# A change to a kernel

A Trainium2 kernel in raw Bass. Each change is traced through the code before it is run; then its result is given, and at the end why.

## The inputs

From the reference program:

~~~python
D_MODEL = 1024
BATCH = 1
SEQ = 512
DEPTH = 2
CHUNK = 64
N_META = 16
Q_BLOCK = 128
N_MIXERS = 3
NEG_INF = -1e30
REL_BUCKETS = 32
REL_MAX_DIST = 128
REL_HEADS = 16
D_FF = 2816
A_HEADS = 8
A_HD = 64
A_VD = 2 * A_HD
B_HEADS = 16
B_Q_RANK = 256
B_KV_RANK = 256
B_VD = 64
IDX_HEADS = 8
IDX_DIM = 64
TOPK_MAX = 256
C_Q_HEADS = 16
C_KV_HEADS = 2
C_GROUP = C_Q_HEADS // C_KV_HEADS
C_HD = 64
WINDOW = 128
WINDOW_CHUNKS = -(-WINDOW // CHUNK)
C_BEHIND = WINDOW_CHUNKS * CHUNK
DEPTH_2 = 1
HEAD_DIM = 64
ATTN_PATTERNS = ((128, 1), (512, 4), (2048, 16))
N_PATTERNS = 3
HEADS_PER_PATTERN = 4
N_ATTN_HEADS = N_PATTERNS * HEADS_PER_PATTERN
ATTN_WIDTH = N_ATTN_HEADS * HEAD_DIM
ATTN_OUT_WIDTH = HEADS_PER_PATTERN * HEAD_DIM
N_KEYS = ATTN_PATTERNS[0][0] // ATTN_PATTERNS[0][1] + 1
REL_MAX_DIST_2 = 2048
SSM_GROUP = 16
SSM_STATE = 64
SSM_WIDTH = 512
SSM_GROUPS = SSM_WIDTH // SSM_GROUP
DT_MIN = 1e-3
DT_MAX = 1e-1
MEM_LEN = 256
XATTN_HEADS = 4
XATTN_HEAD_DIM = 128
def setup_inputs(seed=0):
    out = dict(first_inputs(seed))
    for name, value in second_inputs(seed + 1).items():
        if name != "x":
            out[name + "_2"] = value
    return out
def setup_inputs(seed=0):
    import zlib
    import numpy as np
    out = dict(_drawn_inputs(seed))
    spreads = {}
    factors = {'a_lambda': 3.415,
     'b_q_norm': 8.0,
     'ffn1_norm_2': 8.0,
     'mix_norm_2': 8.0,
     'ssm_a_re_2': 64.0,
     'ssm_a_im_2': 35.472,
     'ssm_log_dt_2': 41.12,
     'ssm_b_re_2': 52.808,
     'ssm_b_im_2': 50.616,
     'ssm_c_re_2': 51.896,
     'ssm_c_im_2': 50.04,
     'mem_norm_2': 8.0,
     'ffn2_norm_2': 24.288,
     'final_norm_2': 7.944,
     'rel_table_2': 3.618}
    for name, (base, spread) in spreads.items():
        noise = np.random.default_rng([zlib.crc32(name.encode()), seed]).standard_normal(out[name].shape)
        drawn = base * np.exp(spread * noise) if base else spread * noise
        out[name] = __import__('jax').numpy.asarray(drawn.astype(out[name].dtype))
    for name, factor in factors.items():
        out[name] = (out[name] * factor).astype(out[name].dtype)
    return out
~~~

## The kernel

This version passes the check below. Parts that the changes do not touch are left out, as marked.

~~~python
import math
from contextlib import ExitStack
import numpy as np
import concourse.bass as bass
from concourse import mybir
F32 = mybir.dt.float32
F32R = mybir.dt.float32r
I32 = mybir.dt.int32
ALU = mybir.AluOpType
ACT = mybir.ActivationFunctionType
AX = mybir.AxisListType
P = 128
D = 1024
KC = D // P
META = 16
SEQ = 512
TOK = META + SEQ
# ... lines 18 to 21 left out
BUCKETS = 32
QT = SEQ // P
A_HEADS = 8
# ... lines 25 to 38 left out
BIAS_LEN = TOK + P - 1
D0, D1 = 2 * SEQ - 1, 2 * P - 1
DIL_LEN = D0 + 2 * D1
FFN_SEMS = (
    "w0 w1 f0 f1 f2 f3 f4 f5 rounded split x_hi x_lo squared sq_on summed rooted up_mm up_free up_gate "
    "up_silu up_prod g_hi g_lo dn_mm dn_h")
STAGE_SEMS = {
    "c_": (
        "loaded filled vec_mm vec_ev zeroed moved"),
    "fa_": FFN_SEMS,
    "a_": (
# ... lines 50 to 56 stand in the diff
    "bl_": (
        "there_g there_i there_cq there_kv there_q sq_a sq_d summed rooted normed idx_mm cq_mm kv_mm took "
        "gained kidx_sum q_sums kv_sum kidx_root q_mean q_root kv_root weighed kidx_on ckv_on qidx_mm"),
    "l_": (
        "q_mm q_ev squared added_sq ssq_mm i_mm relued i_added v_mm v_ev u_mean u_root scored logits expd "
# ... lines 62 to 64 left out
    "s_": (
        "c_in w0 w1 w2 w3 rounded split x_hi x_lo sq_a summed rooted normed chunk_mm u_ready b_wid c_wid b_turned "
        "c_turned b_taken c_taken shape tn0 tn1 rotated bu_mm scanned y_mm y_pre gated"),
    "d_": (
        "c_bd c_mem w0 w1 w2 w3 rounded split m_hi m_lo m_sq m_part m_mm m_root m_on proj_mm ev_a "
# ... lines 70 to 80 left out
def build(nc, x_t, meta_t, mem_t, bias_onehot, dil_onehot, rel_bias, dil_table, gains, wi, wo, w_out,
# ... lines 82 to 84 left out
    with top:
        def sb(ctx, name, shape, dt=F32):
            return ctx.enter_context(nc.sbuf_tensor(name, shape, dt))
# ... lines 88 to 96 left out
        def sems(ctx, tag):
            hold, got = armed.pop(tag)
            ctx.callback(hold.close)
            return got
# ... lines 101 to 104 left out
        acc = top.enter_context(nc.psum_tensor("acc", [P, 8, 512], F32))
        h = sb(top, "h", [P, KC, TOK])
        ident = sb(top, "ident", [P, P])
# ... lines 108 to 131 left out
        with ExitStack() as st:
# ... lines 133 to 138 left out
            loaded, filled, vec_mm, vec_ev, zeroed, moved = sems(st, "c_")
# ... lines 140 to 199 left out
        def ffn_stage(tag, at, n, parts, following, beside=(), ahead=None):
            pieces = split_tokens(n)
# ... lines 202 to 204 left out
            UP, DN = KC * 2 * P, HF * P
            LOADS, SLOT_LOADS = FC + 2 * KC, HF + KC
            FIRST = (4, 2)
            EXTRA = sum(FIRST) - 2
            last_part = len(parts) - 1
            with ExitStack() as st:
                xh = sb(st, tag + "xh", [P, KC, n], F32R)
                xl = sb(st, tag + "xl", [P, KC, n], F32R)
# ... lines 213 to 215 left out
                wh = sb(st, tag + "wh", [P, 2, UP], F32R)
                wl = sb(st, tag + "wl", [P, 2, UP], F32R)
# ... lines 218 to 242 left out
                with nc.Block() as block:
# ... lines 244 to 362 left out
                    def _(act):
# ... lines 364 to 379 left out
                        def root(p):
                            act.wait_ge(summed, 1 + p + 1)
                            act.activation(folded(rstd[:, :], n), acc[:, up_base(p, 1) + 2:up_base(p, 1) + 2 + np_, 0:wide],
                                           ACT.Sqrt, scale=1.0 / D, bias=eps_t[:, :]).then_inc(rooted, 1)
# ... lines 384 to 434 left out
                    def _(dve):
                        def split_weights(b, n_, done):
                            dve.wait_ge(rounded, done)
                            dve.tensor_tensor(wl[:, b, 0:n_], raw[:, b, 0:n_], wh[:, b, 0:n_].bitcast(F32),
                                              ALU.subtract).then_inc(split, 1)
# ... lines 440 to 494 left out
                        for p in range(len(parts)):
                            dve.wait_ge(rooted, 1 + p + 1)
# ... lines 497 to 533 left out
        BIAS0 = META + (QT - 1) * P
# ... lines 535 to 538 left out
        def diff_stage():
            REAL = range(1, QT + 1)
            HD3, CH = 3 * A_HEADS, KC * P
            NW = HD3 + KC
            RING = 4
            with ExitStack() as st:
                xh = sb(st, "a_xh", [P, KC, TOK], F32R)
                xl = sb(st, "a_xl", [P, KC, TOK], F32R)
                raw = sb(st, "a_raw", [P, RING, CH])
                wh = sb(st, "a_wh", [P, RING, CH], F32R)
                wl = sb(st, "a_wl", [P, RING, CH], F32R)
# ... lines 550 to 554 left out
                vm = sb(st, "a_vm", [META, A_HEADS, P])
# ... lines 556 to 561 left out
                qkm = sb(st, "a_qkm", [P, 2, A_HEADS, META])
                lgm = sb(st, "a_lgm", [META, 2, A_HEADS, META])
                pdm = sb(st, "a_pdm", [META, A_HEADS * META])
                mxm = sb(st, "a_mxm", [META, 2, A_HEADS])
                rm = sb(st, "a_rm", [META, 2, A_HEADS])
                ptmm = sb(st, "a_ptmm", [META, A_HEADS * META])
                om = sb(st, "a_om", [P, 2, A_HEADS * META])
# ... lines 569 to 574 left out
                lam_dot = sb(st, "a_lam_dot", [P, 2])
                lam_exp = sb(st, "a_lam_exp", [P, 2])
                nlam = sb(st, "a_nlam", [P, 1])
                g_qk = sb(st, "a_g_qk", [P, 2])
                g_sub = sb(st, "a_g_sub", [P, 1])
# ... lines 580 to 592 stand in the diff
                    return 4 * n + t
                def bias_at(t):
                    return BIAS0 - t * P + P - META
                with nc.Block() as block:
                    @block.sync
                    def _(sp):
                        def weights(c):
                            if c < HD3:
                                src = a_qkv[c // 3].rearrange("p (k s n) -> p k s n", k=KC, s=3)[:, :, c % 3, :]
                                to = raw[:, c % RING, :].rearrange("p (k n) -> p k n", k=KC)
                            else:
                                src, to = w_out[0, c - HD3], raw[:, c % RING, :]
# ... lines 605 to 612 left out
                        for c in range(RING, NW):
# ... lines 614 to 617 left out
                    def _(pool):
                        def split_weights(c):
                            pool.wait_ge(rounded, 1 + c + 1)
                            pool.tensor_tensor(wl[:, c % RING, :], raw[:, c % RING, :],
                                               wh[:, c % RING, :].bitcast(F32), ALU.subtract).then_inc(split, 1)
                        for c in range(2):
                            split_weights(c)
                        for k in range(1, KC, 2):
# ... lines 626 to 632 stand in the diff
                    def _(pe):
                        def product(c, b, to, first=False):
                            a, n = pieces[b]
                            for k in range(KC):
                                if first:
                                    pe.wait_ge((x_lo_d, x_lo_p)[k % 2], 1 + k // 2 + 1)
                                ks = slice(k * P, k * P + P)
                                for x, part in ((wh, xh), (wh, xl), (wl, xh)):
                                    last = pe.matmul(to, x[:, c % RING, ks], part[:, k, a:a + n],
                                                     start=k == 0 and x is wh and part is xh,
                                                     stop=k == KC - 1 and x is wl)
                            return last
                        def projected(n, s, halves=(0, 1)):
                            c = 3 * n + s
                            pe.wait_ge(split, 1 + c + 1)
                            for b in halves:
                                last = product(c, b, acc[:, b, 0:wide], first=c == 0 and b == 0)
                            if halves[-1] == 1:
                                last.then_inc(proj_mm, 1)
                        def sums(n):
                            pe.wait_ge(ev_q, 1 + 2 * n + 2)
                            if n >= 2:
                                pe.wait_ge(o_sq, 1 + n - 1)
                                pe.wait_ge(o_root, 1 + n - 1)
                            for s in range(2):
                                pe.matmul(acc[:, N_BANK + s, :], ones64[:, :], sq[:, s, META:], start=True, stop=True)
                            pe.matmul(acc[:, O_BANK, 256:256 + 2 * META], ones64[:, :], sq[:, :, 0:META],
                                      start=True, stop=True).then_inc(summed, 1)
                        def turn_values(n):
                            pe.wait_ge(ev_v, 1 + n + 1)
                            pe.transpose(acc[0:META, 1, 0:P], vt[:, 0:META], ident[:, :])
                            for j in range(QT):
                                last = pe.transpose(acc[:, 0, j * P:(j + 1) * P],
                                                    vt[:, META + j * P:META + (j + 1) * P], ident[:, :])
                            last.then_inc(v_turn, 1)
                        def scores(n, t):
# ... lines 669 to 671 left out
                            def one(m, to, at, first, end):
                                ms = slice(64 * m, 64 * m + 64)
# ... lines 674 to 681 left out
                        def turn(n, t):
                            s = t % 2
                            pe.wait_ge(weighed, 1 + step(n, t))
                            if n or t > 1:
                                pe.wait_ge(pt_there, 1 + step(n, t) - 1)
# ... lines 687 to 692 left out
                        def outputs(n):
                            pe.wait_ge(pt_there, 1 + step(n, QT))
                            pe.matmul(acc[:, O_BANK, :], vm[:, n, :], ptm[:, :], start=True, stop=False)
                            for j in range(QT):
                                last = pe.matmul(acc[:, O_BANK, j * P:], v[:, n % 2, j * P:(j + 1) * P],
                                                 pt[:, j, j * P:], start=False, stop=j == QT - 1)
                            last.then_inc(pv_mm, 1)
                        def out_sum(n):
                            pe.wait_ge(o_sq, 1 + n + 1)
                            pe.wait_ge(rooted, 1 + min(n + 2, A_HEADS))
                            pe.matmul(acc[:, N_BANK, :], ones[:, :], ow[:, 0, META:], start=True,
                                      stop=True).then_inc(o_sum, 1)
                        pe.wait_ge(sq_a, 2)
                        for b, (a, n) in enumerate(pieces):
                            last = pe.matmul(acc[:, 2 + b, 0:n], ones[:, :], sq[:, 0, a:a + n], start=False, stop=True)
                        last.then_inc(nsum, 1)
                        projected(0, 0)
                        pe.wait_ge(ev_q, 1 + 1)
                        projected(0, 1)
# ... lines 712 to 797 stand in the diff
                        def round_weights(c):
                            act.wait_ge(there[c % RING], 1 + 16 * (c // RING + 1))
                            act.activation(wh[:, c % RING, :], raw[:, c % RING, :], ACT.Copy).then_inc(rounded, 1)
                        def take_product(n, s):
                            c = 3 * n + s
                            act.wait_ge(proj_mm, 1 + c + 1)
                            src = acc[:, 0:2, 0:wide]
                            if s < 2:
                                if n:
                                    act.wait_ge(qk_on, 1 + n)
                                act.activation(folded(sq[:, s, :], TOK), src, ACT.Square)
                                act.activation(folded(qk[:, n % 2, s, :], TOK), src, ACT.Copy).then_inc(ev_q, 1)
# ... lines 810 to 813 left out
                        def root(n):
                            act.wait_ge(summed, 1 + n + 1)
                            act.activation(sq[:, :, META:], acc[:, N_BANK:N_BANK + 2, :], ACT.Sqrt, scale=1.0 / 64, bias=eps_t[:, :])
                            act.activation(sq[:, :, 0:META], acc[:, O_BANK, 256:256 + 2 * META].rearrange(
                                "p (s t) -> p s t", s=2), ACT.Sqrt, scale=1.0 / 64, bias=eps_t[:, :]).then_inc(rooted, 1)
                        def natural_values(n):
                            act.wait_ge(v_turn, 1 + n + 1)
                            act.activation(vm[:, n, :], acc[0:META, 1, 0:P], ACT.Copy)
                            act.activation(v[:, n % 2, :], acc[:, 0, :], ACT.Copy).then_inc(v_nat, 1)
                        def exps(n, t):
                            s, keys = t % 2, META + t * P
                            act.wait_ge(logits, 1 + step(n, t))
                            for m in range(2):
                                last = act.activation(lg[:, s, m, 0:keys], lg[:, s, m, 0:keys], ACT.Exp, scale=-1.0,
                                                      bias=nmx[:, s, m:m + 1], accum_out=den[:, s, m:m + 1])
                            last.then_inc(expd, 1)
                        def spread(n, t):
                            act.wait_ge(turned, 1 + step(n, t))
# ... lines 832 to 838 left out
                        def take_output(n):
                            act.wait_ge(pv_mm, 1 + n + 1)
                            if n:
                                act.wait_ge(o_on, 1 + n)
                            act.activation(ow[:, 0, META:], acc[:, O_BANK, :], ACT.Square)
                            act.activation(o[:, n, META:], acc[:, O_BANK, :], ACT.Copy).then_inc(o_sq, 1)
                        def out_root(n):
                            act.wait_ge(o_sum, 1 + n + 1)
                            act.activation(ow[:, 1, META:], acc[:, N_BANK, :], ACT.Sqrt, scale=1.0 / P,
                                           bias=eps_t[:, :]).then_inc(o_root, 1)
                        def round_output(k):
                            act.wait_ge(o_on, 1 + k + 1)
                            act.activation(xh[:, k, META:], o[:, k, META:], ACT.Copy).then_inc(oh, 1)
                        act.activation(sq[:, 0, :], h[:, KC - 1, :], ACT.Square).then_inc(sq_a, 1)
                        act.wait_ge(nsum, 2)
                        act.activation(folded(ow[:, 0, :], TOK), acc[:, 2:4, 0:wide], ACT.Sqrt,
                                       scale=1.0 / D, bias=eps_t[:, :]).then_inc(nroot, 1)
                        round_weights(0)
                        for k in range(KC):
# ... lines 858 to 860 left out
                            act.activation(xh[:, k, :], lg[:, 0, k % 2, :], ACT.Copy).then_inc(x_hi, 1)
                        for c in range(2, RING):
                            round_weights(c)
                        act.wait_ge(c_dot, 2)
                        act.activation(lam_exp[:, :], lam_dot[:, :], ACT.Exp).then_inc(c_exp, 1)
                        take_product(0, 0)
                        take_product(0, 1)
# ... lines 868 to 916 stand in the diff
                                round_weights(HD3 + c + RING)
                    @block.vector
                    def _(dve):
                        def logit(n, t):
# ... lines 921 to 923 left out
                            dve.wait_ge(scored, 1 + step(n, max(t, 2)))
                            for m in range(2):
                                dve.tensor_tensor_reduce(lg[:, s, m, lo:keys], acc[:, S_BANK + m, at0:at0 + keys - lo],
                                                         bias[:, m, n, y0 + lo:y0 + keys], -1.0, 3e38, ALU.add, ALU.min,
# ... lines 928 to 934 left out
                            if t == QT:
                                dve.drain()
                                dve.tensor_tensor(nmx[:, s, :], nmx[:, s, :], nm4[:, :], ALU.min).then_inc(logits, 1)
                            else:
                                dve.drain()
                                dve.sem_inc(logits, 1)
                        def weigh(n, t):
                            s, keys = t % 2, META + t * P
                            dve.wait_ge(expd, 1 + step(n, t))
# ... lines 944 to 946 left out
                            if step(n, t) > 2:
                                dve.wait_ge(turned, 1 + step(n, t) - 2)
# ... lines 949 to 953 left out
                        def norm_heads(n):
                            dve.wait_ge(rooted, 1 + n + 1)
# ... lines 956 to 961 left out
                            dve.tensor_copy(qkm[:, :, n, :], qk[:, n % 2, :, 0:META]).then_inc(qk_on, 1)
                        def norm_output(n):
                            dve.wait_ge(o_root, 1 + n + 1)
                            dve.reciprocal(ow[:, 1, META:], ow[:, 1, META:])
                            dve.drain()
                            dve.scalar_tensor_tensor(o[:, n, META:], o[:, n, META:], g_sub[:, :], ow[:, 1, META:],
                                                     ALU.mult, ALU.mult).then_inc(o_on, 1)
# ... lines 969 to 975 stand in the diff
                        for k in range(KC):
                            if k >= 2:
                                dve.wait_ge((x_lo_d, x_lo_p)[k % 2], 1 + (k - 2) // 2 + 1)
                            dve.scalar_tensor_tensor(lg[:, 0, k % 2, :], h[:, k, :], gain[:, 1, k:k + 1], ow[:, 0, :],
                                                     ALU.mult, ALU.mult).then_inc(normed, 1)
                            if k % 2 == 0:
                                dve.wait_ge(x_hi, 1 + k + 1)
                                dve.tensor_tensor(xl[:, k, :], lg[:, 0, 0, :], xh[:, k, :].bitcast(F32),
                                                  ALU.subtract).then_inc(x_lo_d, 1)
# ... lines 985 to 991 left out
                        dve.scalar_tensor_tensor(nlam[:, :], lam_exp[:, 1:2], -LAMBDA_INIT, lam_exp[:, 0:1],
                                                 ALU.add, ALU.subtract)
                        dve.wait_ge(c_bw, 17)
                        dve.memset(bw[0:CHUNK, :, TOK - CHUNK:TOK], MASKED)
                        dve.drain()
                        norm_heads(0)
# ... lines 998 to 1011 stand in the diff
                                dve.drain()
                                dve.tensor_tensor(lgm[:, :, :, :], lgm[:, :, :, :], mxm[:, :, :].unsqueeze(3).to_broadcast(
                                    [META, 2, A_HEADS, META]), ALU.subtract).then_inc(m_logits, 1)
                            weigh(n, 1)
                            weigh(n, 2)
                            if not ahead:
                                dve.wait_ge(m_expd, 2)
                                dve.tensor_reduce(rm[:, :, :], lgm[:, :, :, :], AX.X, ALU.add)
# ... lines 1020 to 1024 left out
                                dve.tensor_tensor(lgm[:, :, :, :], lgm[:, :, :, :], rm[:, :, :].unsqueeze(3).to_broadcast(
                                    [META, 2, A_HEADS, META]), ALU.mult)
                                dve.drain()
                                dve.tensor_tensor(pdm[:, :], lgm[:, 0, :, :].rearrange("p h t -> p (h t)"),
                                                  lgm[:, 1, :, :].rearrange("p h t -> p (h t)"),
                                                  ALU.add).then_inc(m_weighed, 1)
                            logit(n, 3)
                            weigh(n, 3)
                            logit(n, 4)
# ... lines 1034 to 1052 stand in the diff
                                              folded(h[:, c, :], TOK), ALU.add).then_inc(added, 1)
        IDX_COLS = 4 * SEQ + TOK
        EARLY = IDX_COLS + 4 * TOK + 6 * SEQ + 2 * SEQ + 3 * 2 * RANK
        def early_parts(early):
            at, parts = 0, []
            for cols, shape, names in ((4 * SEQ, "p (c t) -> p c t", {"c": 4}), (TOK, None, {}),
# ... lines 1059 to 1062 left out
                part = early[:, at:at + cols]
                parts.append(part.rearrange(shape, **names) if shape else part)
                at += cols
            return parts
        def dsa_stage():
            with ExitStack() as st:
# ... lines 1069 to 1079 left out
                c_bw, uq0, uq1, uq2, uv_there = sems(st, "b_")
# ... lines 1081 to 1085 left out
        def latents(st, ckv, g_lat, widx, eps_q, uv, bw, c_bw, early, uq_there, uv_there):
# ... lines 1087 to 1099 left out
            (there_g, there_i, there_cq, there_kv, there_q, sq_a, sq_d, summed, rooted, normed, idx_mm, cq_mm,
             kv_mm, took, gained, kidx_sum, q_sums, kv_sum, kidx_root, q_mean, q_root, kv_root, weighed, kidx_on, ckv_on,
             qidx_mm) = sems(st, "bl_")
            pieces = split_tokens(TOK)
# ... lines 1104 to 1108 left out
            with nc.Block() as block:
# ... lines 1110 to 1121 left out
                def _(pe):
# ... lines 1123 to 1152 left out
                    pe.wait_ge(rooted, 2)
# ... lines 1154 to 1246 left out
        def latent_heads(st, ckv, vals, valm, g_lat, widx, eps_q, mb, mix, uv, bw, c_bw, early, uq_there, uv_there):
# ... lines 1248 to 1255 left out
            WIDTHS = [keys for _, _, keys, _ in REAL_TILES]
            LG_HEAD = sum(WIDTHS)
# ... lines 1258 to 1289 left out
            def lg_of(g):
                hd, t = STEPS_[g]
                at = LG_HEAD * (hd % 2) + sum(WIDTHS[:t])
                return early[:, at:at + WIDTHS[t]]
            with nc.Block() as block:
# ... lines 1295 to 1315 left out
                def _(pe):
# ... lines 1317 to 1326 left out
                    def sums(hd):
                        pe.wait_ge(added_sq, 1 + hd + 1)
                        for t in range(NT):
                            last = pe.matmul(acc[:, 7, B_HEADS * t + hd:B_HEADS * t + hd + 1], sq_sum[:, hd % 2, t * P:(t + 1) * P],
                                             ones[:, 0:1], start=True, stop=True)
                        last.then_inc(ssq_mm, 1)
                    def index_scores(n):
                        i, hd, a, b = jobs[n]
                        hs = slice(64 * (hd % 2), 64 * (hd % 2) + 64)
# ... lines 1336 to 1339 left out
                    def values(n):
                        j, half = v_jobs[n]
                        rows, at = (META, 0) if j < 0 else (P, META + j * P)
# ... lines 1343 to 1349 left out
                    def scores(g):
# ... lines 1351 to 1359 left out
                    def turn(g):
# ... lines 1361 to 1373 left out
                    def outputs(hd):
                        u = hd % 2
                        hs = slice(hd * 64, hd * 64 + 64)
                        pe.wait_ge(pt_ready, 1 + NT * (hd + 1))
                        pe.matmul(acc[0:64, O_BANK, :], valm[:, hs], ptm[0:META, u, :], start=True, stop=False)
                        for j in range(QT):
                            last = pe.matmul(acc[0:64, O_BANK, j * P:], vals[:, j, hs], pt[:, u, j, j * P:],
                                             start=False, stop=j == QT - 1)
                        last.then_inc(pv_mm, 1)
# ... lines 1383 to 1416 left out
                def _(act):
# ... lines 1418 to 1442 left out
                    def exps(g):
                        lg = lg_of(g)
                        act.wait_ge(logits, 1 + g + 1)
                        act.activation(lg, lg, ACT.Exp, scale=-1.0, bias=nmx[:, g % 8:g % 8 + 1],
                                       accum_out=den[:, g % 8:g % 8 + 1]).then_inc(expd, 1)
                    def spread(g):
# ... lines 1449 to 1542 left out
        MIX_RING, READY = 4, 3
        def mixer_stage(tables):
            with ExitStack() as st:
# ... lines 1546 to 1548 left out
                with ExitStack() as s1:
                    xn = sb(s1, "m_xn", [P, KC, SEQ])
                    xh = sb(s1, "m_xh", [P, KC, SEQ], F32R)
                    xl = sb(s1, "m_xl", [P, KC, SEQ], F32R)
# ... lines 1553 to 1707 left out
        def scan_stage(st, xn, xh, xl, ring, yg, tables):
            mag, sin_, cos_ = (tables.v[:, n, :] for n in (tables.MAG, tables.SIN, tables.COS))
            (NR, NI, DEN, C_RE, C_IM, T0, T1, T2, T3) = range(9)
            GATES = 3 * KC
            GATE_BANK = (6, 7)
            EARLY = 2
            U = 4
            NW, RING = U + GATES + READY, MIX_RING
            raw, wh, wl = ring
# ... lines 1717 to 1734 left out
            part = work[:, 0:4, :]
# ... lines 1736 to 1742 left out
            with nc.Block() as block:
# ... lines 1744 to 1796 left out
                def _(pe):
                    def product(j, to, first=False):
                        pe.wait_ge(split, 1 + j + 1)
                        for k in range(KC):
                            if first:
                                pe.wait_ge(x_lo, 1 + k + 1)
                            ks = slice(k * P, (k + 1) * P)
# ... lines 1804 to 2000 left out
        def heads_stage(st, xn, xh, xl, ring, yg, at_, xa):
            NEAR, CH, RING, PAIRS = SEQ + 3, KC * P, MIX_RING, SLOTS // 2
            raw, wh, wl = ring
# ... lines 2004 to 2029 left out
            def step(n, c):
                return SLOTS * n + c
# ... lines 2032 to 2068 left out
            with nc.Block() as block:
# ... lines 2070 to 2111 left out
                def _(pe):
                    def product(j, to, hi, lo):
                        for k in range(KC):
                            ks = slice(k * P, k * P + P)
# ... lines 2116 to 2136 left out
                    def turn_values(u):
# ... lines 2138 to 2150 left out
                    def scores(n, c):
# ... lines 2152 to 2162 left out
                    def turn(n, c):
                        s = c % 2
                        pe.wait_ge(weighed, 1 + step(n, c) + 1)
                        if n or c:
                            pe.wait_ge(pt_there, 1 + step(n, c))
                        for j in range(6):
                            last = pe.transpose(acc[:, T_BANK + j // 4, j % 4 * P:(j % 4 + 1) * P],
                                                lg[:, s, j * P:(j + 1) * P], ident[:, :])
                        last.then_inc(turned, 1)
                    def outputs(n, c):
# ... lines 2173 to 2309 left out
                    def exps(n, c):
                        s = c % 2
                        act.wait_ge(logits, 1 + step(n, c) + 1)
                        act.activation(lg[:, s, :], lg[:, s, :], ACT.Exp, scale=-1.0, bias=nmx[:, s:s + 1],
                                       accum_out=den[:, s:s + 1]).then_inc(expd, 1)
                    def spread(n, c):
                        act.wait_ge(turned, 1 + step(n, c) + 1)
                        if n or c:
                            act.wait_ge(pv_mm, 1 + step(n, c))
                        act.activation(pt[:, :, :].rearrange("p j q -> p (j q)"),
                                       acc[:, T_BANK:T_BANK + 2, :].rearrange("p b q -> p (b q)")[:, 0:WIDE],
                                       ACT.Copy).then_inc(pt_there, 1)
# ... lines 2322 to 2500 left out
        def out_stage(yg, at_, xa):
            GROUPS_ = [("yg", 4), ("yg", 4), ("at", 2), ("xa", 4)]
            NG, GLU = len(GROUPS_), 1
            W = sum(n for _, n in GROUPS_) * P
            RING, HELD = 3, 2
            PARTS = {"yg": (yg, 4, 0), "at": (at_, 2, 4), "xa": (xa, 4, 6)}
            with ExitStack() as st:
# ... lines 2508 to 2520 left out
                NW, EXTRA = 2 * KC, NG - 1
# ... lines 2522 to 2743 left out
    bias = one_hot(two_sided_bucket(rel), np.ones(BIAS_LEN, bool), BUCKETS)
# ... lines 2745 to 2796 left out
    st = lambda v: v.reshape(SC, P).T
# ... lines 2798 to 2804 left out
    for hd in range(SLOTS):
# ... lines 2806 to 2841 left out
~~~

## The check

Each version is built for the chip and then run in the instruction-level simulator with its race detector on. The run must end, and the outputs must be finite and agree with the reference within bounds. A version can fail by a data race, a semaphore race, a deadlock, NaN or inf, wrong values, a read of memory that it has not written, or a refusal by the build. The simulator fills memory that was never written with NaN and refuses most reads of bytes that still belong to an earlier tile.

## Change 1, to the kernel above

~~~diff
--- before.py
+++ after.py
@@ -50,7 +50,7 @@
         "c_in c_bw c_dot c_exp c_mask w0 w1 w2 w3 rounded split sq_a sq_d nsum nroot normed x_hi x_lo_d "
         "x_lo_p proj_mm ev_q ev_v summed rooted qk_on v_turn v_nat scored logits expd weighed turned pt_there "
         "pv_mm o_sq o_sum o_root o_on m_scored m_logits m_expd m_weighed m_turned m_pt m_pv m_sq m_sum m_root "
-        "m_on oh ol hm lm added"),
+        "m_on oh ol_p ol_d hm lm added"),
     "fb_": FFN_SEMS,
     "b_": (
         "c_bw uq0 uq1 uq2 uv_there"),
@@ -580,13 +580,15 @@
                 (c_in, c_bw, c_dot, c_exp, c_mask, w0, w1, w2, w3, rounded, split, sq_a, sq_d, nsum, nroot, normed, x_hi,
                  x_lo_d, x_lo_p, proj_mm, ev_q, ev_v, summed, rooted, qk_on, v_turn, v_nat, scored, logits, expd, weighed,
                  turned, pt_there, pv_mm, o_sq, o_sum, o_root, o_on, m_scored, m_logits, m_expd, m_weighed, m_turned,
-                 m_pt, m_pv, m_sq, m_sum, m_root, m_on, oh, ol, hm, lm, added) = sems(st, "a_")
+                 m_pt, m_pv, m_sq, m_sum, m_root, m_on, oh, ol_p, ol_d, hm, lm, added) = sems(st, "a_")
                 there = [w0, w1, w2, w3]
                 pieces = split_tokens(TOK)
                 wide = TOK // 2
                 bias = bw[:, :, :].rearrange("p (m h) c -> p m h c", m=2)
                 META_AT = 400
                 S_BANK, N_BANK, T_BANK, O_BANK = 2, 4, 6, 7
+                LAST_HEAD = A_HEADS - 1
+                BY_POOL = 6
                 def score_at(t):
                     return META + P if t == 2 else 0
                 def step(n, t):
@@ -626,7 +628,13 @@
                             pool.wait_ge(x_hi, 1 + k + 1)
                             pool.tensor_tensor(xl[:, k, :], lg[:, 0, 1, :], xh[:, k, :].bitcast(F32),
                                                ALU.subtract).then_inc(x_lo_p, 1)
-                        for c in range(2, NW):
+                        for c in range(2, HD3 + RING):
+                            split_weights(c)
+                        for k in range(BY_POOL):
+                            pool.wait_ge(oh, 1 + k + 1)
+                            pool.tensor_tensor(xl[:, k, META:], o[:, k, META:], xh[:, k, META:].bitcast(F32),
+                                               ALU.subtract).then_inc(ol_p, 1)
+                        for c in range(HD3 + RING, NW):
                             split_weights(c)
                         arm(pool, "fb_")
                     @block.tensor
@@ -712,86 +720,118 @@
                         sums(0)
                         projected(0, 2)
                         turn_values(0)
-                        for n in range(A_HEADS):
-                            ahead = n + 1 < A_HEADS
-                            if ahead:
-                                pe.wait_ge(v_nat, 1 + n + 1)
-                                projected(n + 1, 0, (0,))
+                        for n in range(LAST_HEAD):
+                            pe.wait_ge(v_nat, 1 + n + 1)
+                            projected(n + 1, 0, (0,))
                             if n:
                                 out_sum(n - 1)
-                            if ahead:
-                                projected(n + 1, 0, (1,))
+                            projected(n + 1, 0, (1,))
                             pe.wait_ge(qk_on, 1 + n + 1)
                             if n:
                                 pe.wait_ge(logits, 1 + step(n - 1, QT))
                             for t in (1, 2):
                                 scores(n, t)
-                            if ahead:
-                                pe.wait_ge(ev_q, 1 + 2 * (n + 1) + 1)
-                                projected(n + 1, 1)
-                            else:
-                                pe.wait_ge(v_nat, 1 + n + 1)
-                                for hd in range(A_HEADS):
-                                    for m in range(2):
-                                        ms = slice(64 * m, 64 * m + 64)
-                                        last = pe.matmul(acc[0:META, m, hd * META:(hd + 1) * META], qkm[ms, 0, hd, :],
-                                                         qkm[ms, 1, hd, :], start=True, stop=True)
-                                last.then_inc(m_scored, 1)
+                            pe.wait_ge(ev_q, 1 + 2 * (n + 1) + 1)
+                            projected(n + 1, 1)
                             turn(n, 1)
                             pe.wait_ge(logits, 1 + step(n, 2))
                             scores(n, 3)
-                            if ahead:
-                                sums(n + 1)
+                            sums(n + 1)
                             turn(n, 2)
                             pe.wait_ge(logits, 1 + step(n, 3))
                             scores(n, 4)
-                            if ahead:
-                                pe.wait_ge(ev_q, 1 + 2 * (n + 1) + 2)
-                                projected(n + 1, 2, (0,))
-                            else:
-                                pe.wait_ge(m_weighed, 2)
-                                for hd in range(A_HEADS):
-                                    hs = slice(hd * META, (hd + 1) * META)
-                                    last = pe.transpose(acc[0:META, 0, hs], pdm[:, hs], ident[0:META, 0:META])
-                                last.then_inc(m_turned, 1)
+                            pe.wait_ge(ev_q, 1 + 2 * (n + 1) + 2)
+                            projected(n + 1, 2, (0,))
                             turn(n, 3)
-                            if ahead:
-                                projected(n + 1, 2, (1,))
-                            else:
-                                pe.wait_ge(m_pt, 2)
-                                for hd in range(A_HEADS):
-                                    hs = slice(hd * META, (hd + 1) * META)
-                                    last = pe.matmul(acc[:, 1, hs], vm[:, hd, :], ptmm[:, hs], start=True, stop=True)
-                                last.then_inc(m_pv, 1)
+                            projected(n + 1, 2, (1,))
                             if n:
                                 pe.wait_ge(o_sq, 1 + n)
-                            if ahead:
-                                pe.wait_ge(rooted, 1 + n + 2)
+                            pe.wait_ge(rooted, 1 + n + 2)
                             turn(n, 4)
-                            if ahead:
-                                turn_values(n + 1)
+                            turn_values(n + 1)
                             outputs(n)
+                        def out_part(c, b, heads):
+                            a, n = pieces[b]
+                            for k in heads:
+                                if k < BY_POOL:
+                                    pe.wait_ge(ol_p, 1 + k + 1)
+                                else:
+                                    pe.wait_ge(ol_d, 1 + k - BY_POOL + 1)
+                                ks = slice(k * P, k * P + P)
+                                for x, part in ((wh, xh), (wh, xl), (wl, xh)):
+                                    last = pe.matmul(acc[:, 2 * (c % 4) + b, 0:n], x[:, (HD3 + c) % RING, ks],
+                                                     part[:, k, a:a + n], start=k == 0 and x is wh and part is xh,
+                                                     stop=k == KC - 1 and x is wl)
+                            return last
+                        n = LAST_HEAD
+                        pe.wait_ge(v_nat, 1 + n + 1)
+                        out_sum(n - 1)
+                        pe.wait_ge(split, 1 + HD3 + 1)
+                        out_part(0, 1, range(0, 2))
+                        pe.wait_ge(qk_on, 1 + n + 1)
+                        pe.wait_ge(logits, 1 + step(n - 1, QT))
+                        for t in (1, 2):
+                            scores(n, t)
+                        for m in range(2):
+                            for hd in range(A_HEADS):
+                                ms = slice(64 * m, 64 * m + 64)
+                                at = m * P + hd * META
+                                last = pe.matmul(acc[0:META, 0, at:at + META], qkm[ms, 0, hd, :],
+                                                 qkm[ms, 1, hd, :], start=True, stop=True)
+                        last.then_inc(m_scored, 1)
+                        out_part(0, 1, range(2, 4))
+                        turn(n, 1)
+                        pe.wait_ge(logits, 1 + step(n, 2))
+                        scores(n, 3)
+                        out_part(0, 1, range(4, BY_POOL))
+                        turn(n, 2)
+                        pe.wait_ge(logits, 1 + step(n, 3))
+                        scores(n, 4)
+                        pe.wait_ge(split, 1 + HD3 + 2 + 1)
+                        out_part(2, 1, range(0, 2))
+                        pe.wait_ge(m_weighed, 2)
+                        for hd in range(A_HEADS):
+                            hs = slice(hd * META, (hd + 1) * META)
+                            last = pe.transpose(acc[0:META, 0, 2 * P + hd * META:2 * P + (hd + 1) * META], pdm[:, hs],
+                                                ident[0:META, 0:META])
+                        last.then_inc(m_turned, 1)
+                        turn(n, 3)
+                        out_part(2, 1, range(2, 4))
+                        pe.wait_ge(m_pt, 2)
+                        for hd in range(A_HEADS):
+                            hs = slice(hd * META, (hd + 1) * META)
+                            last = pe.matmul(acc[:, 0, 3 * P + hd * META:3 * P + (hd + 1) * META], vm[:, hd, :],
+                                             ptmm[:, hs], start=True, stop=True)
+                        last.then_inc(m_pv, 1)
+                        out_part(2, 1, range(4, BY_POOL))
+                        pe.wait_ge(o_sq, 1 + n)
+                        turn(n, 4)
                         pe.wait_ge(m_sq, 2)
                         pe.matmul(acc[:, 0, 0:P], ones[:, :], om[:, 0, :], start=True, stop=True).then_inc(m_sum, 1)
-                        out_sum(A_HEADS - 1)
+                        outputs(n)
+                        pe.wait_ge(logits, 1 + step(n, QT))
+                        out_part(1, 1, range(0, BY_POOL))
+                        out_sum(n)
+                        for c in (0, 2, 1):
+                            out_part(c, 1, (BY_POOL,))
                         pe.wait_ge(hm, 2)
                         pe.wait_ge(lm, 2)
                         pe.wait_ge(m_root, 2)
+                        for c in range(2):
+                            out_part(c, 0, range(0, LAST_HEAD))
+                        for c in range(2):
+                            for b in range(2):
+                                last = out_part(c, b, (LAST_HEAD,))
+                            last.then_inc(proj_mm, 1)
                         pe.wait_ge(o_root, 1 + A_HEADS)
-                        for c in range(KC):
+                        out_part(2, 1, (LAST_HEAD,))
+                        out_part(2, 0, range(KC)).then_inc(proj_mm, 1)
+                        for c in range(3, KC):
                             pe.wait_ge(split, 1 + HD3 + c + 1)
                             if c >= 4:
                                 pe.wait_ge(added, 1 + c - 3)
                             for b in range(2):
-                                a, n = pieces[b]
-                                for k in range(KC):
-                                    if c == 0 and b == 0:
-                                        pe.wait_ge(ol, 1 + k + 1)
-                                    ks = slice(k * P, k * P + P)
-                                    for x, part in ((wh, xh), (wh, xl), (wl, xh)):
-                                        last = pe.matmul(acc[:, 2 * (c % 4) + b, 0:n], x[:, (HD3 + c) % RING, ks],
-                                                         part[:, k, a:a + n], start=k == 0 and x is wh and part is xh,
-                                                         stop=k == KC - 1 and x is wl)
+                                last = out_part(c, b, range(KC))
                             last.then_inc(proj_mm, 1)
                     @block.scalar
                     def _(act):
@@ -868,49 +908,53 @@
                         root(0)
                         take_product(0, 2)
                         natural_values(0)
-                        for n in range(A_HEADS):
-                            ahead = n + 1 < A_HEADS
+                        for n in range(LAST_HEAD):
                             if n:
                                 out_root(n - 1)
-                            if ahead:
-                                take_product(n + 1, 0)
+                            take_product(n + 1, 0)
                             exps(n, 1)
                             exps(n, 2)
-                            if ahead:
-                                take_product(n + 1, 1)
-                            else:
-                                act.wait_ge(m_logits, 2)
-                                act.activation(lgm[:, :, :, :], lgm[:, :, :, :], ACT.Exp).then_inc(m_expd, 1)
+                            take_product(n + 1, 1)
                             spread(n, 1)
                             exps(n, 3)
-                            if ahead:
-                                root(n + 1)
+                            root(n + 1)
                             spread(n, 2)
                             exps(n, 4)
-                            if not ahead:
-                                act.wait_ge(m_turned, 2)
-                                act.activation(ptmm[:, :], acc[0:META, 0, 0:P], ACT.Copy).then_inc(m_pt, 1)
                             spread(n, 3)
-                            if ahead:
-                                take_product(n + 1, 2)
-                            else:
-                                for k in range(A_HEADS - 1):
+                            take_product(n + 1, 2)
+                            spread(n, 4)
+                            natural_values(n + 1)
+                            if n + 1 == LAST_HEAD:
+                                for k in range(BY_POOL):
                                     round_output(k)
-                                act.wait_ge(m_pv, 2)
-                                act.activation(om[:, 0, :], acc[:, 1, 0:P], ACT.Square)
-                                act.activation(o[:, :, 0:META], acc[:, 1, 0:P].rearrange("p (h t) -> p h t", h=A_HEADS),
-                                               ACT.Copy).then_inc(m_sq, 1)
-                            spread(n, 4)
-                            if ahead:
-                                natural_values(n + 1)
                             take_output(n)
+                        n = LAST_HEAD
+                        out_root(n - 1)
+                        exps(n, 1)
+                        exps(n, 2)
+                        act.wait_ge(m_logits, 2)
+                        act.activation(lgm[:, :, :, :], lgm[:, :, :, :], ACT.Exp).then_inc(m_expd, 1)
+                        spread(n, 1)
+                        exps(n, 3)
+                        spread(n, 2)
+                        exps(n, 4)
+                        act.wait_ge(m_turned, 2)
+                        act.activation(ptmm[:, :], acc[0:META, 0, 2 * P:3 * P], ACT.Copy).then_inc(m_pt, 1)
+                        spread(n, 3)
+                        act.wait_ge(m_pv, 2)
+                        act.activation(om[:, 0, :], acc[:, 0, 3 * P:4 * P], ACT.Square)
+                        act.activation(o[:, :, 0:META], acc[:, 0, 3 * P:4 * P].rearrange("p (h t) -> p h t", h=A_HEADS),
+                                       ACT.Copy).then_inc(m_sq, 1)
+                        spread(n, 4)
                         act.wait_ge(m_sum, 2)
                         act.activation(om[:, 1, :], acc[:, 0, 0:P], ACT.Sqrt, scale=1.0 / P,
                                        bias=eps_t[:, :]).then_inc(m_root, 1)
-                        out_root(A_HEADS - 1)
+                        round_output(n - 1)
                         act.wait_ge(m_on, 2)
                         act.activation(xh[:, :, 0:META], o[:, :, 0:META], ACT.Copy).then_inc(hm, 1)
-                        round_output(A_HEADS - 1)
+                        take_output(n)
+                        out_root(n)
+                        round_output(n)
                         for c in range(KC):
                             act.wait_ge(proj_mm, 1 + HD3 + c + 1)
                             if HD3 + c + RING < NW:
@@ -969,7 +1013,7 @@
                         def rest_of_output(k):
                             dve.wait_ge(oh, 1 + k + 1)
                             dve.tensor_tensor(xl[:, k, META:], o[:, k, META:], xh[:, k, META:].bitcast(F32),
-                                              ALU.subtract).then_inc(ol, 1)
+                                              ALU.subtract).then_inc(ol_d, 1)
                         dve.wait_ge(nroot, 2)
                         dve.reciprocal(ow[:, 0, :], ow[:, 0, :])
                         dve.drain()
@@ -998,14 +1042,14 @@
                         dve.wait_ge(x_lo_p, 1 + KC // 2)
                         for n in range(A_HEADS):
                             ahead = n + 1 < A_HEADS
-                            if n:
+                            if n and ahead:
                                 norm_output(n - 1)
                             logit(n, 1)
                             logit(n, 2)
                             if not ahead:
                                 dve.wait_ge(m_scored, 2)
                                 dve.tensor_tensor(lgm[:, :, :, :],
-                                                  acc[0:META, 0:2, 0:P].rearrange("p m (h t) -> p m h t", h=A_HEADS),
+                                                  acc[0:META, 0, 0:2 * P].rearrange("p (m h t) -> p m h t", m=2, h=A_HEADS),
                                                   bias[0:META, :, :, BIAS0:BIAS0 + META], ALU.add)
                                 dve.drain()
                                 dve.tensor_reduce(mxm[:, :, :], lgm[:, :, :, :], AX.X, ALU.max)
@@ -1034,19 +1078,19 @@
                             weigh(n, 4)
                             if ahead:
                                 norm_heads(n + 1)
-                        for k in range(A_HEADS - 1):
-                            rest_of_output(k)
+                        norm_output(LAST_HEAD - 1)
                         dve.wait_ge(m_root, 2)
                         dve.reciprocal(om[:, 1, :], om[:, 1, :])
                         dve.drain()
                         dve.scalar_tensor_tensor(o[:, :, 0:META], o[:, :, 0:META], g_sub[:, :],
                                                  om[:, 1, :].rearrange("p (h t) -> p h t", h=A_HEADS),
                                                  ALU.mult, ALU.mult).then_inc(m_on, 1)
-                        norm_output(A_HEADS - 1)
+                        rest_of_output(LAST_HEAD - 1)
                         dve.wait_ge(hm, 2)
                         dve.tensor_tensor(xl[:, :, 0:META], o[:, :, 0:META], xh[:, :, 0:META].bitcast(F32),
                                           ALU.subtract).then_inc(lm, 1)
-                        rest_of_output(A_HEADS - 1)
+                        norm_output(LAST_HEAD)
+                        rest_of_output(LAST_HEAD)
                         for c in range(KC):
                             dve.wait_ge(proj_mm, 1 + HD3 + c + 1)
                             dve.tensor_tensor(folded(h[:, c, :], TOK), acc[:, 2 * (c % 4):2 * (c % 4) + 2, 0:wide],
~~~

### Trace

1. The hunks, in order.
- Semaphores: `ol` becomes `ol_p` and `ol_d`; `LAST_HEAD` = 7, `BY_POOL` = 6. HD3 = 24, RING = 4, NW = 32; waits carry a base of 1.
- Pool: after split c = 27, `xl[:, k, META:]` for k 0..5, waiting on `oh`, incrementing `ol_p`; then splits 28..31.
- PE: head 7 peeled; `out_part(c, b, heads)` accumulates into bank 2·(c%4)+b, interleaved with head 7; meta scores, transposes and values all move into bank 0.
- ACT: `round_output` 0..5 moves into trip n = 6; head 7 peeled; meta reads from bank 0.
- DVE: `rest_of_output` increments `ol_d`; `norm_output(6)` moves behind trip 7; `lgm` reads bank 0 columns 0:256.

2. Counts. `ol_p` ends at 7; PE asks k+2 for k ≤ 5. `ol_d` is raised by `rest_of_output(6)` and `(7)`: PE asks 2 for k = 6 and 3 for k = 7. `oh` goes 0..5, 6, 7 in ACT order. `proj_mm` is raised for c = 0, 1, 2, then 3..7. Each count matches. `dve.wait_ge(oh, 8)` and `pool.wait_ge(oh, k+2)` share one in-order producer, so no increment is ambiguous.

3. Cycle through `round_output` in trip 6? It needs `o_on` ≥ 7, from `norm_output(5)` at the start of DVE trip 6, behind `out_root(5)` at the start of ACT trip 6. Both come earlier. Pool must first finish split 27, needing `rounded` ≥ 29. The ring frees slot 27%4 = 3 after `projected(7, 2)` (c = 23), inside PE trip 6. The lines that load and round it (605 to 612, 614 to 617, 810 to 813) are left out. PE's `out_part(0, 1, range(0, 2))` precedes `scores(7, 1)` and needs only these, so no printed line forms a cycle.

4. Overwrite of `xh`/`xl` while projections read them? ACT's `round_output` follows `natural_values(7)`, which waits `v_turn` ≥ 9 from `turn_values(7)`, issued after `projected(7, 2, (1,))`. The Trainium skill, "TensorE: Matmul & The Clock Gate", states that matmuls complete in program order. Pool's writes follow through `oh`. The piece b = 1 covers tokens 264..527, none of them meta, and k ≤ 5 is guarded by `ol_p`. Slot 0 weights wait `split` ≥ 26.

5. Deferred `norm_output(6)`. It needs `o_root` ≥ 8, raised by `out_root(6)` at the start of ACT's head 7. `take_output(7)` waits `o_on` ≥ 8 before rewriting `ow[:, 0]`, and precedes `out_root(7)`, which rewrites `ow[:, 1]`. `round_output(6)` also waits `o_on` ≥ 8. DVE reaches it after `weigh(7, 4)`, which needs `expd` and `turned` ≥ 1 + step(7, 2); neither depends on `o_on`. The tail chain runs `m_root` → `m_on` → `hm` → `take_output(7)` → `out_sum(7)` → `o_root` 9 → `norm_output(7)` → `oh` 9 → `ol_d` 3. PE waits `ol_d` ≥ 3 only after `out_sum(7)`. `ol_d` ≥ 2 needs `m_root` and `round_output(6)`, both earlier. Acyclic.

6. Bank 1, `out_part(0, 1)`, `start=True` at k = 0. Last reader: `natural_values(7)` on `acc[0:META, 1, 0:P]`; closed by `pe.wait_ge(v_nat, 9)`. No meta work touches bank 1 now, so the group stays open undisturbed to k = 7.

7. Bank 5, `out_part(2, 1)`. It is N_BANK+1, last read by `root(7)`; `out_sum(6)` waits `rooted` ≥ 1 + min(8, 8) = 9. `out_sum` writes bank 4 only. Does `turn` or `spread` use bank 5 for t = 4, where five tiles are transposed? Lines 687 to 692 and 832 to 838 are left out. The printed waits before `turn(n, 4)` in the passing code are `o_sq` ≥ 1+n, which guards readers of bank 7, and `rooted` ≥ n+3, whose `root` also reads `acc[:, O_BANK, 256:...]`; both are explained by bank 7, and neither points to bank 5.

8. Bank 3, `out_part(1, 1, range(0, 6))`. It is S_BANK+1, read by `logit(7, 4)`; closed by `pe.wait_ge(logits, 1 + step(n, QT))`. The weights are slot 25%4 = 1 with no own `split` wait, but `split` ≥ 27 was met earlier and Pool raises `split` once per c in order, so c = 25 is counted. Bank 2 opens later, after the same `logits` wait. Bank 4 for `out_part(2, 0)` follows `o_root` ≥ 9. Banks 6 and 7 for c = 3 come after `ol_d` ≥ 3, which descends from `take_output(7)` and `spread(7, 4)`.

9. Bank 0, reader against writer. Scores write columns 0:256 after `v_nat` ≥ 9. DVE reads after `m_scored`; the next PE write, columns 256:384, waits `m_weighed` ≥ 2, raised later on DVE. ACT reads 256:384 after `m_turned`; the values at 384:512 wait `m_pt`. ACT reads them after `m_pv`; the sum into 0:128 waits `m_sq`. `out_part(c, 0)` waits `m_root`, `hm`, `lm`. Every meta group there is a single `start=True, stop=True` matmul, so cleared written-bits lose nothing. The layout `at = m * P + hd * META` matches `"p (m h t)"` with 2·8·16 = 256.

10. Bank 0, writer against writer. The meta scores use `qkm[ms, 0, hd, :]` with `ms = slice(64 * m, 64 * m + 64)`: m = 0 starts at SBUF partition 0, m = 1 at partition 64, so they are different row tiles. The old code wrote `acc[0:META, m, ...]`, one bank per row tile. The new loop writes `acc[0:META, 0, at:at + META]` for both. Running it: (m 0, hd 7) writes columns 112:128 from row tile 0; the next instruction, (m 1, hd 0), writes columns 128:144 from row tile 64. Same bank, same quadrant (partitions 0..15), 16 fp32 columns each.

11. Is anything between them? No `wait_ge`, no increment, no drain; only the last of the sixteen carries `m_scored`. The Trainium skill, "PSUM — Partial Sum Buffer", says different row tiles may not access one bank at the same time, that software has to synchronise them, and that two such writes into one bank and quadrant raised the collision error at four or more columns. Matmuls on distinct row groups run concurrently, starting a few nanoseconds apart, so program order of start and end does not keep the writes apart. Reordering the loop to m outer leaves one such boundary in place. This is an unordered PSUM bank conflict.

12. Remaining accumulation and operands. Bank 1: k 0..5, 6, 7; bank 3: 0..5, 6, 7; bank 5: 0..5, 6, 7; banks 0 and 2: 0..6, 7; bank 4: 0..7. Each group starts once and stops once. Pool's new subtract has SBUF operands only, in the form of its earlier `xl` write; no tensor is added.

13. Weighing. The semaphore counts, the deferred normalisation and the cross-engine bank hand-overs close on printed lines; the use of bank 5 by the unprinted `turn` stays open. The fault that rests on printed lines is step 11: two row tiles write bank 0, quadrant 0, back to back with no synchronisation, on every schedule, midway through head 7. The forecast is a data race at that pair; a pass needs the pair to be accepted on queue order alone.

Verdict before the run: it fails with a data race (chance of passing: 30 in 100).

### Result

The version failed with a data race.

~~~text
PsumBankConflict: PSUM bank conflict (core 0): PE WRITE(acc) and the earlier PE WRITE(acc) both use PSUM bank 0, partitions 0-31, and nothing orders them: the earlier instruction is PE instruction #4623 and engine PE is only synchronized with PE instructions through #4604. PSUM collision: two Tensor Engine matmuls from different row tiles (stationary operands at SBUF partitions 0 and 64, tiling mode 64x32) write the same PSUM bank quadrant (partitions 0-15 and 0-15) without ordering. The PE array runs different row tiles of one tiling mode concurrently; on trn2 this is NRT error 1004 (PSUM_COLLISION) at 4 or more fp32 columns per matmul and silently wrong sums at 1-2 columns.
Prior Instruction I-3395 :  PE Matmult out=[dt.float32@acc_set+112:[[4096, 16], [1, 16]]] in=[dt.float32@a_qkm_set+240:[[256, 64], [1, 16]], dt.float32@a_qkm_set+112:[[256, 64], [1, 16]]] start_tensor_calc=True stop_tensor_calc=True tile_size=(64, 32) tile_position=(0, 0) 
Current Instruction I-3396 :  PE Matmult out=[dt.float32@acc_set+128:[[4096, 16], [1, 16]]] in=[dt.float32@a_qkm_set+16512:[[256, 64], [1, 16]], dt.float32@a_qkm_set+16384:[[256, 64], [1, 16]]] start_tensor_calc=True stop_tensor_calc=True tile_size=(64, 32) tile_position=(64, 0) 
Prior Instruction Traceback:
  File
~~~

## Trying a fix

Steps 10 and 11 found this fault: instruction I-3395 at `acc` offset 112 is the m = 0, hd = 7 score; I-3396 at 128 is m = 1, hd = 0. Tile positions (0, 0) and (64, 0) need a completion wait between them.

~~~diff
--- before.py
+++ after.py
@@ -779,5 +779,7 @@
                                 last = pe.matmul(acc[0:META, 0, at:at + META], qkm[ms, 0, hd, :],
                                                  qkm[ms, 1, hd, :], start=True, stop=True)
-                        last.then_inc(m_scored, 1)
+                            last.then_inc(m_scored, 1)
+                            if m == 0:
+                                pe.wait_ge(m_scored, 2)
                         out_part(0, 1, range(2, 4))
                         turn(n, 1)
@@ -1048,5 +1050,5 @@
                             logit(n, 2)
                             if not ahead:
-                                dve.wait_ge(m_scored, 2)
+                                dve.wait_ge(m_scored, 3)
                                 dve.tensor_tensor(lgm[:, :, :, :],
                                                   acc[0:META, 0, 0:2 * P].rearrange("p (m h t) -> p m h t", m=2, h=A_HEADS),
~~~

PE now waits for the last m = 0 score before row tile 64 writes bank 0. `m_scored` goes from 1 to 2 and then 3; DVE waits for 3, so it reads both halves. The wait needs only earlier PE work, hence no cycle. A wrong count is unlikely; the larger risk is a second fault behind the first, such as the unprinted use of banks by `turn` or a ring wait in left-out lines. Chance of passing: 80 in 100.

The patched version passed the check.

The run confirms that completion of the m = 0 scores before row tile 64 starts is enough for the check; the patched version was not run on a chip. The patch cures the fault and keeps the scores of both row tiles in bank 0. Both hunks ran together. The cause's "need a completion wait between them" is too narrow: separate banks would also do, though not bank 1 as before the change, since `out_part(0, 1)` now has its group open there. The risks at left-out lines were guesses, and none showed.

## Why change 1 failed

The deciding rule is from the Trainium skill, "PSUM — Partial Sum Buffer": different row tiles may not write one bank quadrant together, and software must order them. Before the change, `acc[0:META, m, ...]` gave each row tile its own bank. A chip would be harmed too: that page reports error 1004 at 4 or more fp32 columns (not run here).

The trace in hindsight. Steps 10 and 11 decided the verdict and hold. Step 1's "all move into bank 0" is wrong for the transposes and the m = 0 scores: they were in bank 0 before, and the transposes only change columns. Step 5's "neither depends on `o_on`" holds only for `o_on` ≥ 8: `turn(7, 2)` stands behind `out_part(0, 1, range(4, BY_POOL))`, whose `ol_p` wait needs `oh` and so `o_on` ≥ 7. That count comes earlier, so the step's conclusion stands.

Steps 3 and 7 rested on left-out lines: the weight ring for slot 3, and whether `turn` or `spread` touch bank 5. Step 8 also relied on partly unprinted `logit` and `spread` code, so step 13 said too much in having the bank hand-overs close on printed lines. The failing run stopped at the conflict. The patched version keeps those lines and still accumulates in bank 5, so both doubts close in the simulator only. The trace named no second fault.

To carry over. When a change packs matmul outputs from separate PSUM banks into one bank, compare the start partitions of their stationary operands: where different row tiles of one tiling mode would write one bank quadrant, give them separate banks or quadrants, or put a wait or an explicit drain between them. Where the increment added for that wait is on a semaphore that a later reader of both outputs also waits on, that reader's count has to rise with it.
